# A change to a kernel

A Trainium2 kernel in Tile for eight cores. Each change is traced through the code before it is run; then its result is given, and at the end why.

## The inputs

From the reference program:

~~~python
D_MODEL = 1024
BATCH = 1
SEQ = 1024
DEPTH = 1
CTX_LEN = 256
GRID_W = 64
HEAD_DIM = 64
BRANCH_WIDTH = 512
N_BRANCH = 3
A_HEADS = 8
A_KV_HEADS = 2
WINDOW = 128
B_HEADS = 8
B_KV_HEADS = 2
C_HEADS = 4
C_DK = 128
C_DV = 128
CHUNK = 64
BLOCK = 128
D_FF = 2816
CONV_W = 3
ROPE_THETA = 10000.0
AXIS_ROPE_DIM = HEAD_DIM // 2
N_MOD = 6
EPS = 1e-6
NEG_BIG = -1e30
PROJ_SIZES = (A_HEADS * HEAD_DIM, A_KV_HEADS * HEAD_DIM, A_KV_HEADS * HEAD_DIM,
              B_HEADS * HEAD_DIM, B_KV_HEADS * HEAD_DIM, B_KV_HEADS * HEAD_DIM,
              C_HEADS * C_DK, C_HEADS * C_DK, C_HEADS * C_DK, C_HEADS * C_DV, C_HEADS * C_DV,
              N_BRANCH * D_MODEL)
PROJ_WIDTH = sum(PROJ_SIZES)
kernel_name = 'hybrid_gated_swa_axial_hgrn2_dit'
_drawn_inputs = setup_float32
def setup_float32(seed: int = 0) -> dict:
    key = jax.random.key(0)
    ks = jax.random.split(key, 22)
    nrm = lambda k, shape, s: jax.random.normal(k, shape, jnp.float32) * s
    L = DEPTH
    return {
        'x': nrm(ks[0], (BATCH, SEQ, D_MODEL), 1.0),
        'c': nrm(ks[1], (BATCH, D_MODEL), 1.0),
        'ctx': nrm(ks[2], (BATCH, CTX_LEN, D_MODEL), 1.0),
        'c_ctx': nrm(ks[3], (D_MODEL,), 1.0),
        'w_mod': nrm(ks[4], (L, D_MODEL, N_MOD * D_MODEL), 0.5 * D_MODEL ** -0.5),
        'b_mod': nrm(ks[5], (L, N_MOD * D_MODEL), 0.02),
        'norm_mix': 1.0 + nrm(ks[6], (L, D_MODEL), 0.05),
        'norm_ffn': 1.0 + nrm(ks[7], (L, D_MODEL), 0.05),
        'w_in': nrm(ks[8], (L, D_MODEL, PROJ_WIDTH), D_MODEL ** -0.5),
        'sink_a': nrm(ks[9], (L, A_HEADS), 0.5),
        'qn_b': 1.0 + nrm(ks[10], (L, HEAD_DIM), 0.05),
        'kn_b': 1.0 + nrm(ks[11], (L, HEAD_DIM), 0.05),
        'lb_fwd': nrm(ks[12], (L, C_HEADS * C_DK), 1.0),
        'lb_bwd': nrm(ks[13], (L, C_HEADS * C_DK), 1.0),
        'gn_c': 1.0 + nrm(ks[14], (L, C_DV), 0.05),
        'w_branch': nrm(ks[15], (L, N_BRANCH, BRANCH_WIDTH, D_MODEL), BRANCH_WIDTH ** -0.5),
        'w_out': nrm(ks[16], (L, D_MODEL, D_MODEL), D_MODEL ** -0.5),
        'w_up': nrm(ks[17], (L, D_MODEL, 2 * D_FF), D_MODEL ** -0.5),
        'w_dw': nrm(ks[18], (L, CONV_W, 2 * D_FF), CONV_W ** -0.5),
        'b_dw': nrm(ks[19], (L, 2 * D_FF), 0.02),
        'w_down': nrm(ks[20], (L, D_FF, D_MODEL), D_FF ** -0.5),
        'norm_final': 1.0 + nrm(ks[21], (D_MODEL,), 0.05),
    }
def setup_float32(seed=0):
    import zlib
    import numpy as np
    out = dict(_drawn_inputs(seed))
    spreads = {}
    factors = {'ctx': 4.834,
     'b_mod': 2.888,
     'norm_mix': 6.753,
     'norm_ffn': 3.6,
     'sink_a': 8.0,
     'qn_b': 8.0,
     'kn_b': 8.0,
     'gn_c': 8.0,
     'b_dw': 22.115}
    for name, (base, spread) in spreads.items():
        noise = np.random.default_rng([zlib.crc32(name.encode()), seed]).standard_normal(out[name].shape)
        drawn = base * np.exp(spread * noise) if base else spread * noise
        out[name] = jnp.asarray(drawn.astype(out[name].dtype))
    for name, factor in factors.items():
        out[name] = (out[name] * factor).astype(out[name].dtype)
    return out
def setup_inputs():
    return {k: jnp.asarray(v).astype(jnp.bfloat16) for k, v in setup_float32(0).items()}
~~~

## The kernel

This version passes the check below. Parts that the changes do not touch are left out, as marked.

~~~python
import numpy as np
import ml_dtypes
from contextlib import ExitStack
from concourse import mybir
import concourse.bass as bass
from concourse.libnrt import PhysicalAddress, logical_to_physical_core_id, get_dma_mask_from_physical
BF = mybir.dt.bfloat16
F32 = mybir.dt.float32
I32 = mybir.dt.int32
U8 = mybir.dt.uint8
AF = mybir.ActivationFunctionType
OP = mybir.AluOpType
AX = mybir.AxisListType
G8 = [list(range(8))]
EPS = 1e-6
def input_shard_spec():
    ax = ("core_a", "core_b", "hbm")
    return {"x": (None, ax, None), "ctx": (None, ax, None)}
def _tables():
    p = np.arange(128)
    ident = (p[:, None] == p[None, :]).astype(np.float32)
    anti = (p[:, None] + p[None, :] == 127).astype(np.float32)
# ... lines 23 to 26 left out
    B = 1
# ... lines 28 to 47 left out
def kernel(tc, ins, outs):
    with ExitStack() as es:
        _body(tc, ins, outs, es)
def _body(tc, ins, outs, es):
    nc = tc.nc
    T, SP = nc.tensor, nc.sync
# ... lines 54 to 57 left out
        def __init__(self, eng):
            self.eng = eng
        def __getattr__(self, n):
            f = getattr(self.eng, n)
            if n not in names:
                return f
            def g(*a, **k):
                i = f(*a, **k)
                return tc.keep_in_program_order(i) if hold[0] else i
            return g
    V, A, P = InOrder(nc.vector), InOrder(nc.scalar), InOrder(nc.gpsimd)
    act, tt, ts, stt = A.activation, V.tensor_tensor, V.tensor_scalar, V.scalar_tensor_tensor
    strict = [True]
    def pin(i):
        return tc.keep_in_program_order(i) if strict[0] else i
    def ptt(*a):
        return tc.keep_in_program_order(P.tensor_tensor(*a))
    def mm(*a, **k):
        return pin(T.matmul(*a, **k))
    def tr(*a):
        return pin(T.transpose(*a))
    def run(g, n=None):
        while n is None or n > 0:
            if next(g, 0) == 0:
                return
            n = None if n is None else n - 1
# ... lines 84 to 91 left out
    ps = es.enter_context(tc.psum_pool(name="ps", bufs=4))
    pa = es.enter_context(tc.psum_pool(name="pa", bufs=2))
    def pst(shape, dt=F32):
        return ps.tile(shape, dt, name="mm")
    def psh(shape, dt=F32):
        return pa.tile(shape, dt, name="hg")
    slots = {"KT": "s0", "Sall": "s3", "qhp": "s3", "mg": "s3", "xo": "s3", "fB": "s18", "xm": "s19", "X0": "s18", "X1": "s0", "X3": "s5",
             "E": "s19", "dSl": "s19", "Rm": "s17", "mr": "s17", "pay": "s5", "tg": "s5", "mgb": "s6", "qf": "s6",
             "mT": "s7", "kh2": "s7", "mgb1": "s8", "xmb": "s8", "gch": "s40", "dgm": "s40", "kh0": "s8", "h2T": "s9", "sc": "s9", "kls": "s11", "ch": "s11", "ob0": "s11", "ob1": "s15",
             "osend": "s12", "payc": "s12", "xhT": "s13", "vct": "s30", "kcs": "s30", "Kp": "s31", "yc": "s31", "kc": "s32", "VAl": "s32", "kl": "s15", "Sb": "s14", "gc": "s13", "xh": "s18", "cx": "s3", "junk0": "s14", "junk": "s14", "gfin": "s22",
             "qT0": "s20", "qT1": "s21", "kh1": "s22", "kh3": "s23"}
    def sb(shape, dt, name):
        return cp.tile(shape, dt, name=name, tag="t" + slots.get(name, "_" + name))
    KT = sb([128, 10, 4, 192], BF, "KT")
    VV = sb([128, 10, 4, 65], BF, "VV")
# ... lines 107 to 126 left out
    def send(i, dst, src, pat):
        kind = "rearrange" if "S f" in pat.split("->")[0] or "S e" in pat.split("->")[0] else "repeat"
        return i, dst, cc.remote_dma_broadcast_einops(dst, src, remote_sem=cc.sems[i], **{kind: pat})
    def wait(t_):
        cc.wait_inc(cc.sems[t_[0]], t_[2], acquire=[t_[1]])
    A2A, AG = "R p S f -> S p R f", "R p f -> S p R f"
    xt = sb([128, 1024], BF, "xt")
    cx = sb([32, 1024], BF, "cx")
    rows = sb([64, 128], BF, "rows")
    cbf = sb([128, 384], BF, "cbf")
    ident, anti, ones = cbf[:, 0:128], cbf[:, 128:256], cbf[:, 256:384]
    def rowload(eng, i, nm, n):
        src = ins[nm][:] if nm == "c_ctx" else ins[nm][0]
        eng.dma_start(out=rows[i:i + n], in_=src.rearrange("(a b) -> a b", b=128))
# ... lines 141 to 144 left out
    A.dma_start(out=xt[:], in_=ins["x"][0])
    P.dma_start(out=cx[:], in_=ins["ctx"][0])
    rowload(P, 0, "norm_mix", 8)
    rowload(P, 8, "norm_ffn", 8)
# ... lines 149 to 154 left out
    def wload(parts, shape=(128, 8, 512), w=None):
        w = wp.tile(list(shape), BF, name="w") if w is None else w
        for o, i in parts:
            dst = o(w)
            h = max(1, dst.shape[1] // 2)
            for lo, hi in ((0, h), (h, dst.shape[1])) if dst.shape[1] > 1 and len(parts) == 1 else ((0, dst.shape[1]),):
                ins_ = SP.dma_start(out=dst[:, lo:hi], in_=i[:, lo:hi])
                loads.append(ins_)
                if gate:
                    tc.add_manual_dep(ins_.ins, gate[0].ins.name, mybir.DependencyInfo(mybir.DependencyClass.Sync, mybir.DependencyReason.DATA), reason="halo first")
                if len(loads) > 3:
                    tc.add_manual_dep(ins_.ins, loads[-4].ins.name, mybir.DependencyInfo(mybir.DependencyClass.Sync, mybir.DependencyReason.DATA), reason="pace")
# ... lines 167 to 178 left out
    def later(out, in_):
        small.append(lambda: SP.dma_start(out=out, in_=in_))
# ... lines 181 to 189 left out
    def win(c0):
        return wload([(lambda w: w[:], w_in[:, :, c0:c0 + 512])])
# ... lines 192 to 213 left out
    def rstd_of(*a):
        h, hold[0] = hold[0], False
        r = rstd_(*a)
        hold[0] = h
        return r
    def rstd_(ss, n, name, np_=None, w=None):
        np_, w = np_ or ss.shape[0], w or ss.shape[1]
        def t_(sfx, dt=F32):
            return tp.tile([128, w], dt, name="r%d%s" % (w, sfx))[0:np_]
# ... lines 223 to 242 left out
    def rstd_sq(ss, name):
        t = sb([128, 2], F32, name)
        V.reduce_sum(t[:, 0:1], ss[:], axis=AX.X)
        act(t[:, 1:2], t[:, 0:1], AF.Sqrt, scale=1.0 / 1024, bias=epst[:])
        V.reciprocal(t[:, 0:1], t[:, 1:2])
        return t[:, 0:1]
# ... lines 249 to 255 left out
    def gather(dst, src, pat, **kw):
        pairs = [(dst, src)] if not isinstance(dst, list) else list(zip(dst, src))
        with tc.collective(replica_groups=G8, shared_outs=[d for d, _ in pairs], sems=len(pairs)) as cc:
            ns = [cc.remote_dma_broadcast_einops(d, s, remote_sem=r, **{kw.get("kind", "repeat"): pat}) for (d, s), r in zip(pairs, cc.sems)]
            for (d, s), r, n in zip(pairs, cc.sems, ns):
                cc.wait_inc(r, n, acquire=[d])
    def pms(*a):
        tc.keep_in_program_order(P.memset(*a))
# ... lines 264 to 268 left out
    E = sb([128, 8, 128], F32, "E")
# ... lines 270 to 294 left out
    ssc = sb([32, 1], F32, "ssc")
    act(junk[0:32], cx[:], AF.Square, accum_out=ssc[:])
    rx = rstd_of(ssx, 1024, "rx")
    rc = rstd_of(ssc, 1024, "rc")
    xh = sb([128, 1024], BF, "xh")
    ts(xh[:], xt[:], rx, None, OP.mult)
    ch = sb([32, 1024], BF, "ch")
    ts(ch[:], cx[:], rc, None, OP.mult)
    xp = pst([128, 8, 128], BF)
    for k in range(8):
# ... lines 305 to 316 left out
    tt(mods[:], mod_g[:].rearrange("p r (i c) -> p (r i) c", c=2), vecT[:, 16:32].unsqueeze(2).broadcast_to([128, 16, 2]), OP.add)
    s1 = sb([128, 8, 2], F32, "s1")
    stt(s1[:], mods[:, 8:16], 1.0, vecT[:, 0:8].unsqueeze(2).broadcast_to([128, 8, 2]), OP.add, OP.mult)
    hT = sb([128, 8, 160], BF, "hT")
    for k in range(8):
        ts(hT[:, k, 0:128], xhT[:, k, 0:128], s1[:, k, 0:1], mods[:, k, 0:1], OP.mult, OP.add)
        if k % 2:
            act(hT[:, k, 128:160], xhT[:, k, 128:160], AF.Identity, bias=mods[:, k, 1:2], scale=s1[:, k, 1:2])
        else:
            ts(hT[:, k, 128:160], xhT[:, k, 128:160], s1[:, k, 1:2], mods[:, k, 1:2], OP.mult, OP.add)
    zqs, qbs = {}, {}
    def qproj(br, w):
        z = pa.tile([128, 512], F32, name="acc")
        for k in range(8):
            mm(z[:], lhsT=hT[:, k, 0:128], rhs=w[:, k, :], start=k == 0, stop=k == 7)
        zqs[br] = z
    def qfin(br):
        rt = P.tensor_tensor if br == 0 else tt
        z = zqs[br]
        qn = tp.tile([128, 512], F32, name="qn", bufs=1)
# ... lines 337 to 343 left out
        qb = tp.tile([128, 8, 64], BF, name="qb", bufs=3)
# ... lines 345 to 347 left out
        a_ = tp.tile([128, 8, 64], F32, name="dg", bufs=1)
        b_ = tp.tile([128, 8, 64], F32, name="rpa", bufs=1)
        sw = src.rearrange("p h (a b) -> p h a b", b=2)[:, :, :, ::-1]
        rt(a_[:], src, tab[:, 0].unsqueeze(1).broadcast_to([128, 8, 64]), OP.mult)
        yield 1
        rt(b_[:].rearrange("p h (a b) -> p h a b", b=2), sw, tab[:, 1].rearrange("p (a b) -> p a b", b=2).unsqueeze(1).broadcast_to([128, 8, 32, 2]), OP.mult)
        yield 1
        rt(qb[:], a_[:], b_[:], OP.add)
        yield 1
    def qtrans(br, qb):
        qp = pst([64, 8, 128], BF)
        for h in range(8):
            tr(qp[:, h], qb[:, h], ident)
        act(qTs[br][0:64], qp[:], AF.Copy)
    def ssum64(src, n, np_):
        sq = tp.tile([128, 512], F32, name="sq", bufs=1)
        act(sq[0:np_, 0:n * 64], src, AF.Square)
        ss = tp.tile([128, 8], F32, name="ss8")
        V.reduce_sum(ss[0:np_, 0:n], sq[0:np_, 0:n * 64].rearrange("p (a b) -> p a b", b=64), axis=AX.X)
        return ss
    def fproj(dr, w):
        for h in range(4):
# ... lines 370 to 372 left out
            th = tp.tile([128, 160], F32, name="thf")
# ... lines 374 to 380 left out
    kvp = pa.tile([128, 512], F32, name="acc")
    for k in range(8):
        mm(kvp[:], lhsT=hT[:, k, 0:128], rhs=wkv[:, k, :], start=k == 0, stop=k == 7)
    kvc = pa.tile([128, 512], F32, name="acc")
# ... lines 385 to 396 left out
    for t_, i in ((tq, 0), (tk, 1)):
        sw = qkn[:, i].rearrange("p (a b) -> p a b", b=2)[:, :, ::-1]
        tc.keep_in_program_order(P.tensor_tensor(t_[:, 1, 0], t_[:, 0, 0], qkn[:, i], OP.mult))
        tc.keep_in_program_order(P.tensor_tensor(t_[:, 1, 1].rearrange("p (a b) -> p a b", b=2), t_[:, 0, 1].rearrange("p (a b) -> p a b", b=2), sw, OP.mult))
    for t_ in aug:
        pms(t_, 0.0)
# ... lines 403 to 406 left out
    ka = tp.tile([128, 256], F32, name="ka", bufs=1)
    act(ka[:, 0:128], kvp[:, 0:128], AF.Copy)
    sq = tp.tile([128, 512], F32, name="sq", bufs=1)
# ... lines 410 to 416 left out
    rpa = tp.tile([128, 512], F32, name="rpa", bufs=1)
    rpb = tp.tile([128, 512], F32, name="rpb", bufs=1)
# ... lines 419 to 428 left out
    kcn = tp.tile([128, 512], F32, name="qn", bufs=1)
# ... lines 430 to 433 left out
    n0 = send(0, Rf, payF, A2A)
    Kp = sb([64, 4, 192], BF, "Kp")
    kt = pst([64, 4, 128], BF)
    for i in range(4):
        tr(kt[:, i], kk[:, i], ident)
    act(Kp[:, :, 0:128], kt[:], AF.Copy)
    kt = pst([64, 8, 32], BF)
    for i in range(8):
        tr(kt[:, i], kc[:, i], ident[0:32, 0:32])
    act(Kp[:, :, 128:160], kt[:, 0:4], AF.Copy)
    act(Kp[:, :, 160:192], kt[:, 4:8], AF.Copy)
    n3 = send(3, kvdst[0], Kp[:].rearrange("p a b -> p (a b)"), AG)
    n4 = send(4, kvdst[1], Vp[:].rearrange("p a b -> p (a b)"), AG)
    qhp = sb([128, 4, 8, 64], BF, "qhp")
    fB = sb([128, 7, 8, 64], BF, "fB")
    kl = sb([128, 8, 128], BF, "kl")
    kcx = sb([128, 8, 32], BF, "kcx")
    dirv = V.snap(pid_v % 2)
# ... lines 452 to 456 left out
    def cqp():
        for h in range(4):
            z = pst([128, 128])
            for k in range(8):
                mm(z[:], lhsT=wcq[:, k, h * 128:(h + 1) * 128], rhs=hT[:, k, 0:128], start=k == 0, stop=k == 7)
            th = tp.tile([128, 160], F32, name="thf")
            act(th[:, 0:128], z[:], AF.Tanh, scale=0.5)
            stt(pqv[:, 2 * h, 0:128], th[:, 0:128], 1.0, z[:], OP.add, OP.mult)
            V.tensor_copy(pqv[:, 2 * h + 1, 0:128], pqv[:, 2 * h, 0:128][:, ::-1])
    def ci1():
        z = pst([128, 512])
        for k in range(8):
            mm(z[:], lhsT=hT[:, k, 0:128], rhs=wci[:, k, :], start=k == 0, stop=k == 7)
        act(pay2[:, :, 0, 128:256], z[:].rearrange("p (h e) -> p h e", h=4), AF.Copy, scale=0.5)
    def ci2():
        z = pst([128, 512])
        mm(z[:], lhsT=anti, rhs=pay2[:, :, 0, 128:256], start=True, stop=True)
        act(pay2[:, :, 1, 128:256], z[:].rearrange("p (h e) -> p h e", h=4), AF.Copy)
        ns[1] = send(1, Rqv32, payQV, A2A)
    def ci3():
        z2 = pst([128, 512])
        for k in range(8):
            mm(z2[0:32], lhsT=hT[:, k, 128:160], rhs=wci[:, k, :], start=k == 0, stop=k == 7)
        act(payc2[:, :, 0], z2[0:32].rearrange("p (h e) -> p h e", h=4), AF.Copy, scale=0.5)
    def ci4():
        z2 = pst([128, 512])
        mm(z2[0:32], lhsT=anti[0:32, 96:128], rhs=payc2[:, :, 0], start=True, stop=True)
        act(payc2[:, :, 1], z2[0:32].rearrange("p (h e) -> p h e", h=4), AF.Copy)
        ns[2] = send(2, Rc[:], payc[:], A2A)
    kx, zl, S0s = {}, {}, []
    def lv(li):
        B = 1 << (li - 1)
        nb = 128 // (2 * B)
        v5 = lambda t_: t_.rearrange("p s (b h t) -> p s b h t", b=nb, h=2)
        return B, nb, v5, v5(Fl), v5(E[:])
    def f_init():
        wait(n0)
        ts(E[:], Fl, -1.0, 1.0, OP.mult, OP.add)
        act(kl[:], Fl, AF.Copy, scale=-1.0, bias=1.0)
    def f_k(li, on_pool=False):
        B, nb, v5, f5, k5 = lv(li)
        if B == 1:
            kx[li] = kl[:]
        else:
            kx[li] = kh[li % 4][:]
# ... lines 502 to 508 left out
    def f_f(li):
        B, nb, v5, f5, k5 = lv(li)
        if nb > 1:
            tt(f5[:, :, :, 1], f5[:, :, :, 1], f5[:, :, :, 0, B - 1:B].broadcast_to([128, 8, nb, B]), OP.mult)
        else:
            tt(f5[:, :, 0, 1], f5[:, :, 0, 1], f5[:, :, 0, 0, B - 1:B].broadcast_to([128, 8, B]), OP.mult)
    def q_lv(li):
        B, nb, v5, f5, k5 = lv(li)
        pk = lambda t_: t_.rearrange("p s (b t) -> p s b t", b=nb)
        tt(pk(qhp[:, li % 4]), v5(qv)[:, :, :, 1], pk(fB[:, li - 1]), OP.mult)
    def s_lv(li):
        kx_, qx = (kl[:], qv) if li == 0 else (kx[li], qhp[:, li % 4])
        if li < 6:
            n = 16 if li else 32
# ... lines 523 to 550 left out
    def sc_diag():
        for b in range(4):
            c = slice(32 * b, 32 * b + 32)
            P.tensor_copy(sc[c, :, c], sct[c])
# ... lines 555 to 557 left out
    def k_last():
        act(kh[0][:], E[:], AF.Copy)
    def q_last():
        P.tensor_tensor(qf[:], qv, Fl, OP.mult)
    def k_tr():
        kp_ = pst([128, 8, 128], BF)
        for s in range(8):
            tr(kp_[:, s], kh[0][:, s], ident)
        act(kls[:], kp_[:], AF.Copy)
    def d_s():
        for hf in range(2):
            z = pst([128, 4, 128])
            for s in range(4):
                mm(z[:, s], lhsT=kls[:, hf * 4 + s], rhs=vv[:, hf * 4 + s], start=True, stop=True)
            V.tensor_copy(dSl[:, hf * 4:hf * 4 + 4], z[:])
# ... lines 573 to 603 left out
    Sb = sb([128, 8, 128], BF, "Sb")
    def scan():
        V.tensor_copy(Sall[:, bass.ds(order[0], 1)], S0s[0][:].unsqueeze(1))
        for i in range(7):
            d, d1 = order[i], order[i + 1]
            stt(Sall[:, bass.ds(d1, 1)].rearrange("p a b -> p (a b)"), Sall[:, bass.ds(d, 1)].rearrange("p a b -> p (a b)"),
                Fl[:, bass.ds(d, 1), 127:128].rearrange("p a b -> p (a b)"), dSl[:, bass.ds(d, 1)].rearrange("p a b -> p (a b)"), OP.mult, OP.add)
        act(Sb[:, 0:4], Sall[:, 0:4], AF.Copy)
        V.tensor_copy(Sb[:, 4:8], Sall[:, 4:8])
    def o_out():
        for hf in range(2):
            z = pst([128, 4, 128])
            for s in range(4):
                sl = hf * 4 + s
                mm(z[:, s], lhsT=sc[:, sl], rhs=vv[:, sl], start=True, stop=False)
                mm(z[:, s], lhsT=qf[:, sl], rhs=Sb[:, sl], start=False, stop=True)
            act(osend[:, hf * 4:hf * 4 + 4], z[:], AF.Copy)
# ... lines 621 to 624 left out
    def attn_k():
        P.tensor_copy(kcl[0:64], KT[0:64, 1:9, :, 128:160].rearrange("p r a b -> p a r b"))
        P.tensor_copy(vct[:], KT[0:64, 1:9, :, 160:192].rearrange("p r a b -> p a r b"))
    def attn_v():
        vps = pst([128, 2, 4, 64], BF)
        for j in range(2):
            for i in range(4):
                tr(vps[:, j, i], vct[:, i, 4 * j:4 * j + 4].rearrange("p a b -> p (a b)"), ident[0:64, 0:64])
        act(Vc[:, :, :, 0:64], vps[:], AF.Copy)
    pv = V.snap(pid_v + 0)
    def attn_l():
        for g in range(2):
            V.tensor_copy(KAl[0:64, g], KT[0:64, bass.ds(pv, 3), g, 0:128])
        V.tensor_copy(VAl[:], VV[:, bass.ds(pv, 3), 0:2, :])
# ... lines 639 to 674 left out
    def x_gen(br, g):
# ... lines 676 to 684 left out
        y = pa.tile([128, 4, 65], F32, name="acc")
# ... lines 686 to 693 left out
        def scores(c):
            kx, vx, mk = chunks[c]
            z = pst([128, 4, 128])
            mm(z[:], lhsT=kx, rhs=qT[:, 4 * g:4 * g + 4], start=True, stop=mk is None)
            if mk is not None:
                mm(z[:], lhsT=mk, rhs=ident.unsqueeze(1).broadcast_to([128, 4, 128]), start=False, stop=True)
            pt = tp.tile([128, 4, 128], BF, name="pt", bufs=3)
            act(pt[:], z[:], AF.Exp)
            zs.append(pt)
# ... lines 703 to 708 left out
            for i in range(4):
                mm(y[:, i], lhsT=zs[c][:, i], rhs=chunks[c][1], start=(c == 0 and i == 0), stop=(c == n - 1 and i == 3), skip_group_check=True)
        den = tp.tile([128, 4], F32, name="den")
        if br == 0:
            tt(den[:], y[:, :, 64], esk[:, 4 * g:4 * g + 4], OP.add)
        else:
            V.tensor_copy(den[:], y[:, :, 64])
        rin = tp.tile([128, 4], F32, name="rin")
        V.reciprocal(rin[:], den[:])
        tt(yall[br][:, g * 256:(g + 1) * 256].rearrange("p (h d) -> p h d", h=4), y[:, :, 0:64], rin[:].unsqueeze(2).broadcast_to([128, 4, 64]), OP.mult)
    gc = sb([128, 512], F32, "gc")
    tg = sb([128, 6, 512], BF, "tg")
    gch = sb([128, 128], F32, "gch")
    tc.keep_in_program_order(P.tensor_scalar(gch[:], gnr[:], 0.5, None, OP.mult))
    def gates():
        for n_, i in enumerate((-1, 4, 5, 2, 3, 0, 1)):
            w = wcg if i < 0 else wgt[i]
            z = pa.tile([128, 512], F32, name="acc") if n_ < 3 else pst([128, 512])
            for k in range(8):
                mm(z[:], lhsT=hT[:, k, 0:128], rhs=w[:, k, :], start=k == 0, stop=k == 7)
                if k == 3:
                    yield 1
            if i >= 0:
                act(tg[:, i], z[:], AF.Tanh, scale=0.5)
            else:
                th = tp.tile([128, 512], F32, name="sq", bufs=1)
                act(th[:], z[:], AF.Tanh, scale=0.5)
                stt(gc[:], th[:], 1.0, z[:], OP.add, OP.mult)
                gcv = gc[:].rearrange("p (h e) -> p h e", h=4)
                P.tensor_tensor(gcv, gcv, gch[:].unsqueeze(1).broadcast_to([128, 4, 128]), OP.mult)
            yield 1
    mod2 = sb([128, 32], F32, "mod2")
    s4 = sb([128, 8], F32, "s4")
    mod_s2 = sb([128, 4], F32, "mod_s2")
    dwT = sb([128, 4, 44], F32, "dwT")
    def mod_a():
        mp = pst([128, 4])
        for i in range(4):
            for k in range(8):
                mm(mp[:, i:i + 1], lhsT=wm25[:, k, i * 128:(i + 1) * 128], rhs=scT[:, 0, k:k + 1], start=k == 0, stop=k == 7)
        V.tensor_copy(mod_s2[:], mp[:])
        ns[6] = send(6, mod_g2[:], mod_s2[:], AG)
    def mod_b():
        tt(mod2[:], mod_g2[:].rearrange("p a b -> p (a b)"), vecT[:, 32:64], OP.add)
        stt(s4[:], mod2[:, 16:24], 1.0, vecT[:, 8:16], OP.add, OP.mult)
    def ffn_v():
        for i in range(2):
            z = pst([128, 88], BF)
            tr(z[:], dwr[i][:], ident[0:88, 0:88])
            act(dwT[:, 2 * i:2 * i + 2].rearrange("p a b -> p (a b)"), z[:], AF.Copy)
        P.tensor_scalar(dwT[:, :, 0:22], dwT[:, :, 0:22], 0.5, None, OP.mult)
    mrs = []
    def rows_():
        mr = sb([128, 1536], F32, "mr")
        mrs.append(mr)
        m2b = mr[:, 1024:1536].bitcast(BF)
        for name, col0, scale in ((0, 0, 0.5), (1, 24, 1.0)):
            dg = tp.tile([128, 8, 128], BF, name="dg", bufs=1)
            P.tensor_tensor(dg[:], ident.unsqueeze(1).broadcast_to([128, 8, 128]), mod2[:, col0:col0 + 8].unsqueeze(2).broadcast_to([128, 8, 128]), OP.mult)
            yield 1
            for j in range(2):
                z = pst([128, 512])
                mm(z[:], lhsT=ones, rhs=dg[:, 4 * j:4 * j + 4].rearrange("p a b -> p (a b)"), start=True, stop=True)
                act((mr if name else m2b)[:, j * 512:(j + 1) * 512], z[:], AF.Copy, scale=scale)
            yield 1
    wbr, wout = [], []
    wupv = ins["w_up"][0].rearrange("(k p) n -> p k n", p=128)
    wdv = ins["w_down"][0].rearrange("(k p) d -> p k d", p=128)
    fw = {}
    def ffw(nm, n_, w=None):
        if (nm, n_) not in fw:
            if nm == "U":
                fw[nm, n_] = wload([(lambda w: w[:, :, 0:256], wupv[:, :, n_ * 256:n_ * 256 + 256]),
                                    (lambda w: w[:, :, 256:512], wupv[:, :, 2816 + n_ * 256:2816 + n_ * 256 + 256])], (128, 8, 512), w)
            else:
                m = min(4, 22 - 4 * n_)
                fw[nm, n_] = wload([(lambda w: w[:, 0:m, :], wdv[:, 4 * n_:4 * n_ + m, :])], (128, 4, 1024), w)
        return fw[nm, n_]
    def wx(i):
        if i == 0:
            ffw("U", 0, sb([128, 8, 512], BF, "X0"))
        elif i == 1:
            for n_ in (("D", 0), ("U", 1), ("U", 2)):
                ffw(*n_)
        elif i == 2:
            x1 = sb([128, 2, 4096], BF, "X1")
            ffw("D", 1, x1[:, 0].rearrange("p (a b) -> p a b", a=4))
            ffw("U", 3, x1[:, 1].rearrange("p (a b) -> p a b", a=8))
        elif i == 3:
            ffw("U", 4)
        elif i == 4:
            ffw("D", 2)
        elif i == 5:
            ffw("U", 5, sb([128, 8, 512], BF, "X3"))
    def wl():
        for n in (2, 1, 0):
            wbr.append(wload([(lambda w: w[:], ins["w_branch"][0, n].rearrange("(k p) d -> p k d", p=128))], (128, 4, 1024)))
        wo = ins["w_out"][0].rearrange("(k p) d -> p k d", p=128)
        for j in range(2):
            wout.append(wload([(lambda w: w[:], wo[:, 4 * j:4 * j + 4, :])], (128, 4, 1024)))
    yc = sb([128, 512], BF, "yc")
    def yc_():
        zo = pst([128, 512])
        ov = orecv[:].rearrange("p (h d) e -> p h d e", d=2)
        mm(zo[:].rearrange("p (h e) -> p h e", h=4), lhsT=ident, rhs=ov[:, :, 0], start=True, stop=False)
        mm(zo[:].rearrange("p (h e) -> p h e", h=4), lhsT=anti, rhs=ov[:, :, 1], start=False, stop=True)
        osq = tp.tile([128, 512], F32, name="sq", bufs=1)
        act(osq[:], zo[:], AF.Square)
        sso = sb([128, 4], F32, "sso")
        V.reduce_sum(sso[:], osq[:].rearrange("p (h e) -> p h e", h=4), axis=AX.X)
        yg = tp.tile([128, 512], F32, name="rpa", bufs=1)
        tt(yg[:], zo[:], gc[:], OP.mult)
        ro = rstd_of(sso, 128, "ro")
        yield 1
        tt(yc[:].rearrange("p (h e) -> p h e", h=4), yg[:].rearrange("p (h e) -> p h e", h=4), ro.unsqueeze(2).broadcast_to([128, 4, 128]), OP.mult)
    mg = sb([128, 1024], F32, "mg")
    mgb1 = sb([128, 1024], BF, "mgb1")
    mgb = sb([128, 1024], BF, "mgb")
    def scale_out(i):
        w = wout[i // 2][:, 2 * (i % 2):2 * (i % 2) + 2]
        m2b = mrs[0][:, 1024:1536].bitcast(BF)
        tt(w, w, m2b.unsqueeze(1).broadcast_to([128, 2, 1024]), OP.mult)
    def merge(i, n, y):
        yp = pst([128, 4, 128], BF)
        for k in range(4):
            tr(yp[:, k], y[:, k * 128:(k + 1) * 128], ident)
        yT = tp.tile([128, 4, 128], BF, name="yT")
        act(yT[:], yp[:], AF.Copy)
        yield 1
        for j in range(2):
            z = pst([128, 512])
            for k in range(4):
                mm(z[:], lhsT=yT[:, k], rhs=wbr[i][:, k, j * 512:(j + 1) * 512], start=k == 0, stop=k == 3)
            sl = slice(j * 512, (j + 1) * 512)
            if i == 0:
                stt(mg[:, sl], tg[:, 2 * n + j], 1.0, z[:], OP.add, OP.mult)
            else:
                tmp = tp.tile([128, 512], F32, name="rpb", bufs=1)
                stt(tmp[:], tg[:, 2 * n + j], 1.0, z[:], OP.add, OP.mult)
                P.tensor_tensor(mgb1[:, sl], mg[:, sl], tmp[:], OP.add)
            yield 1
    zout = []
    def warm(n, z):
        for _ in range(n):
            mm(z[:, 0:512], lhsT=ident, rhs=xt[:, 0:512], start=True, stop=True)
    def merge_a():
        zz = [psh([128, 512]) for _ in range(2)]
        yTs = []
        for h in range(2):
            yp = (pa.tile([128, 2, 128], BF, name="acc") if h else pst([128, 2, 128], BF))
            for k in range(2):
                tr(yp[:, k], yall[0][:, (2 * h + k) * 128:(2 * h + k + 1) * 128], ident)
            yT = tp.tile([128, 2, 128], BF, name="yT")
            act(yT[:], yp[:], AF.Copy)
            if h == 0:
                yield 1
                act(warmq[:, 0:1], epst[:], AF.Sqrt)
            else:
                mts = [pst([128, 4, 128]) for _ in range(2)]
                for i in range(8):
                    mm(mts[i // 4][:, i % 4], lhsT=mgb1[:, i * 128:(i + 1) * 128], rhs=ident, start=i % 4 == 0, stop=False, skip_group_check=True)
                zout.extend(mts + [pst([128, 512]), pst([128, 256])])
                for j in range(2):
                    mm(zout[2 + j][:], lhsT=ident, rhs=xt[:, (0, 512)[j]:(512, 768)[j]], start=True, stop=False)
            for j in range(2):
                for k in range(2):
                    mm(zz[j][:], lhsT=yT[:, k], rhs=wbr[2][:, 2 * h + k, j * 512:(j + 1) * 512], start=h + k == 0, stop=h + k == 2)
                if h == 1:
                    sl = slice(j * 512, (j + 1) * 512)
                    stt(mgb[:, sl], tg[:, j], 1.0, zz[j][:], OP.add, OP.mult)
            yield 1
    mk = {}
    def lazy(nm):
        mk_ = {"s0": lambda: s_gen(1, 0), "s1": lambda: s_gen(1, 1), "s2": lambda: s_gen(0, 0), "s3": lambda: s_gen(0, 1),
               "x0": lambda: x_gen(1, 0), "x1": lambda: x_gen(1, 1), "x2": lambda: x_gen(0, 0), "x3": lambda: x_gen(0, 1),
               "cx": ctx_gen, "g": gates, "yc": yc_, "rw": rows_, "m0": lambda: merge(0, 2, yc), "m1": lambda: merge(1, 1, yall[1]), "m2": merge_a}
        if nm in mk_ and nm not in mk:
            mk[nm] = mk_[nm]()
        return mk.get(nm)
    def osnd():
        wait(send(7, orecv[:], osend[:], "R p S f -> S p R f"))
    def step(t_):
        nm = t_.split(":")[0]
        ar = int(t_.split(":")[1]) if ":" in t_ else None
        if lazy(nm) is not None:
            run(mk[nm], ar or 1)
        elif nm in ("K", "Kp"):
            f_k(ar, nm == "Kp")
        elif nm == "QP":
            qproj(ar, (waq, wbq)[ar])
            mk["q%d" % ar] = qfin(ar)
        elif nm == "QT":
            qtrans(ar, qbs[ar])
        elif nm == "W":
            wait({0: n0, 3: n3, 4: n4}.get(ar) or ns[ar])
        else:
            f_ = {"cq": cqp, "c1": ci1, "c2": ci2, "c3": ci3, "c4": ci4, "F0": f_init, "F": f_f, "Q": q_lv, "L": s_lv, "E": e_lv, "dg": sc_diag, "kl": k_last,
                  "ql": q_last, "kt": k_tr, "dS": d_s, "scan": scan, "o": o_out, "osnd": osnd, "ak": attn_k, "av": attn_v, "al": attn_l,
                  "sw": scale_out, "ma": mod_a, "mb": mod_b, "fv": ffn_v, "wl": wl, "wx": wx}[nm]
            f_() if ar is None else f_(ar)
    seq = """QP:1 cq q1 F0 K:1 c1 F:1 q1 c2 q1:3 W:3 W:4 ak c3 K:2 F:2 QT:1 c4 QP:0 K:3 q0 F:3 W:1 W:2 s0 Kp:4 Q:1 L:0 Q:2 L:1 E:0 F:4 s0 g Kp:5 L:2 E:1 Q:3 g s0 L:3 E:2 F:5 Kp:6 Q:4 g s0 L:4 E:3 F:6 K:7 Q:5 g s0 L:5 E:4 F:7 kl cx ql q0:3 Q:6 g s0 L:6 E:5 Q:7 wx:0 g s0 L:7 s0 av E:6 E:7 s0:9 kt g s1 x0 s1 x0 g dg s1 x0 dS s1 x0 g cx s1 x0 QT:0 s1 x0 cx s1 x0 s1:9 scan x0 g x0 ma al x0 g s2 x0 s2 o osnd x0 g x0:9 x1 s2 x1 s2 x1 g s2 x1 s2:9 x1 s3 g:2 wl wx:1 x1 s3 x1 W:6 mb s3 x1 s3 rw x1 yc s3:9 x1 rw x1 rw yc x1 fv rw x1 x2 x1:9 sw:0 wx:2 m0 x2 sw:1 m0 x2 m0 wx:3 sw:2 x2 m1 x2 sw:3 m1 x2:9 x3 m1 wx:4 x3 m2 x3 x3:9 m2:9 wx:5"""
    for t_ in seq.split():
        step(t_)
    m5r = mrs[0][:, 0:1024]
    gfin = sb([128, 1024], BF, "gfin")
    A.dma_start(out=gfin[:], in_=ins["norm_final"][:].unsqueeze(0).broadcast_to([128, 1024]))
    junk = sb([128, 1024], BF, "junk")
    mT = sb([128, 8, 128], BF, "mT")
    xm = sb([128, 1024], F32, "xm")
    ssm = sb([128, 4], F32, "ssm")
    mts = zout[0:2]
    zq = [zout[2], zout[3], psh([128, 256])]
    cols = [slice(0, 512), slice(512, 768), slice(768, 1024)]
    wz = pa.tile([128, 512], F32, name="acc")
    mm(zq[2][:], lhsT=ident, rhs=xt[:, cols[2]], start=True, stop=False)
    warm(1, wz)
    for h in range(2):
        for k in range(4):
            mm(mts[h][:, k], lhsT=mgb[:, (4 * h + k) * 128:(4 * h + k + 1) * 128], rhs=ident, start=False, stop=k == 3, skip_group_check=True)
        act(mT[:, 4 * h:4 * h + 4], mts[h][:], AF.Copy)
    warm(1, wz)
    xmb = sb([128, 1024], BF, "xmb")
    for j, c in enumerate(cols):
        for k in range(8):
            mm(zq[j][:], lhsT=mT[:, k], rhs=wout[k // 4][:, k % 4, c], start=False, stop=k == 7)
        if j == 0:
            V.tensor_copy(xm[:, c], zq[0][:])
            act(junk[:, c], xm[:, c], AF.Square, accum_out=ssm[:, 0:1])
            V.tensor_copy(xmb[:, c], xm[:, c])
        else:
            act(junk[:, c], zq[j][:], AF.Square, accum_out=ssm[:, j:j + 1])
            if j == 1:
                V.tensor_copy(xmb[:, c], zq[j][:])
    warm(5, wz)
    rmt = sb([128, 2], F32, "rm")
    V.reduce_sum(rmt[:, 0:1], ssm[:, 0:3], axis=AX.X)
    V.tensor_copy(xmb[:, cols[2]], zq[2][:])
    act(rmt[:, 1:2], rmt[:, 0:1], AF.Sqrt, scale=1.0 / 1024, bias=epst[:])
    act(warmq[:, 0:1], epst[:], AF.Tanh)
    V.reciprocal(rmt[:, 0:1], rmt[:, 1:2])
    dgm = sb([128, 128], BF, "dgm")
    ts(dgm[:], ident, rmt[:, 0:1], None, OP.mult)
    h2T = sb([128, 8, 130], BF, "h2T")
    zh = pst([128, 8, 2])
    for k in range(8):
        mm(zh[:, k], lhsT=xmb[:, k * 128:(k + 1) * 128], rhs=dgm[:, 0:128:127], start=True, stop=True)
    hps = [pst([128, 4, 128]) for _ in range(2)]
    for k in range(8):
        mm(hps[k // 4][:, k % 4], lhsT=xmb[:, k * 128:(k + 1) * 128], rhs=dgm[:], start=True, stop=True)
    hal_s = sb([128, 2, 8], BF, "hal_s")
    zt = sb([128, 8, 2], F32, "zt")
    tt(zt[:], zh[:], s4[:].unsqueeze(2).broadcast_to([128, 8, 2]), OP.mult)
    tt(hal_s[:].rearrange("p c k -> p k c"), zt[:], mod2[:, 8:16].unsqueeze(2).broadcast_to([128, 8, 2]), OP.add)
    wait(send(8, hald, hal_s[:].rearrange("p a b -> p (a b)"), AG))
    gate.append(cc.last_trigger)
    for k in range(4):
        ts(h2T[:, k + 4, 1:129], hps[1][:, k], s4[:, k + 4:k + 5], mod2[:, 12 + k:13 + k], OP.mult, OP.add)
        act(h2T[:, k, 1:129], hps[0][:, k], AF.Identity, bias=mod2[:, 8 + k:9 + k], scale=s4[:, k:k + 1])
    for j in (1, 2):
        act(xm[:, cols[j]], zq[j][:], AF.Copy)
    warm(5, wz)
    ces.close()
    pv2 = V.snap(pid_v + 2)
    V.tensor_copy(h2T[:, :, 0], hal[:, bass.ds(pv, 1), 1].rearrange("p a b -> p (a b)"))
    V.tensor_copy(h2T[:, :, 129], hal[:, bass.ds(pv2, 1), 0].rearrange("p a b -> p (a b)"))
    dn = [pa.tile([128, 512], F32, name="acc") for _ in range(2)]
    st = {}
    def up(i):
        wu = ffw("U", i // 2)
        if i % 4 == 0:
            ffw("D", i // 4)
        us = [psh([128, 130]), pst([128, 130])]
        if i:
            mid(i - 1)
        cv = tp.tile([128, 2, 128], F32, name="pt", bufs=3)
        cv2 = tp.tile([128, 2, 128], F32, name="qb", bufs=3)
        for a in (1, 0):
            for k in range(8):
                mm(us[a][:], lhsT=wu[:, k, a * 256 + (i % 2) * 128:a * 256 + (i % 2) * 128 + 128], rhs=h2T[:, k, :], start=k == 0, stop=k == 7)
        for a in (1, 0):
            c = a * 22 + i
            act(cv[:, a], us[a][:, 1:129], AF.Identity, bias=dwT[:, 3, c:c + 1], scale=dwT[:, 1, c:c + 1])
            stt(cv2[:, a], us[a][:, 0:128], dwT[:, 0, c:c + 1], cv[:, a], OP.mult, OP.add)
            stt(cv[:, a], us[a][:, 2:130], dwT[:, 2, c:c + 1], cv2[:, a], OP.mult, OP.add)
        st[i] = cv
        tg_ = tp.tile([128, 128], F32, name="tgf", bufs=3)
        act(tg_[:], cv[:, 1], AF.Tanh, scale=0.5)
        st[i] = (cv, tg_)
    def mid(i):
        cv, tg_ = st[i]
        sg = tp.tile([128, 128], F32, name="sgf", bufs=3)
        stt(sg[:], tg_[:], 1.0, cv[:, 1], OP.add, OP.mult)
        ab = tp.tile([128, 128], BF, name="ab", bufs=3)
        (P.tensor_tensor if i < 21 else tt)(ab[:], sg[:], cv[:, 0], OP.mult)
        st[i] = ab
    def down(i):
        for j in range(2):
            mm(dn[j][:], lhsT=st[i][:], rhs=fw["D", i // 4][:, i % 4, j * 512:(j + 1) * 512], start=i == 0, stop=i == 21)
    for i in range(22):
        up(i)
        if 2 <= i < 20:
            down(i - 2)
    act(warmq[:, 1:2], epst[:], AF.Sqrt)
    down(18)
    down(19)
    mid(21)
    pieces = [slice(0, 256), slice(256, 512), slice(512, 1024)]
    evs = [wp.tile([128, 4, 1024], BF, name="w") for _ in range(2)]
    fcc = es.enter_context(tc.collective(replica_groups=G8, shared_outs=[e[:] for e in evs], sems=6))
    pieces = [slice(0, 256), slice(256, 512), slice(512, 1024)]
    parts = [(par, pieces[j], j, slice(0, pieces[j].stop - pieces[j].start)) for par, j in ((1, 0), (1, 1), (0, 0), (1, 2), (0, 1), (0, 2))]
    down(20)
    down(21)
    hold[0] = strict[0] = False
    xo = sb([128, 1024], F32, "xo")
    xg = sb([128, 256], F32, "xg")
    sso2 = sb([128, 4], F32, "sso2")
    q4 = [slice(q * 256, q * 256 + 256) for q in range(4)]
    hold[0] = True
    for q in range(4):
        tt(xo[:, q4[q]], dn[q // 2][:, (q % 2) * 256:(q % 2) * 256 + 256], m5r[:, q4[q]], OP.mult)
        if q < 2:
            P.tensor_tensor(xo[:, q4[q]], xo[:, q4[q]], xm[:, q4[q]], OP.add)
        else:
            tt(xo[:, q4[q]], xo[:, q4[q]], xm[:, q4[q]], OP.add)
    P.tensor_tensor(xg[:], xo[:, q4[1]], gfin[:, q4[1]], OP.mult)
    for q in (0, 2, 1):
        act(junk[:, q4[q]], xo[:, q4[q]], AF.Square, accum_out=sso2[:, q:q + 1])
    stt(junk[:, q4[3]], xo[:, q4[3]], 1.0, xo[:, q4[3]], OP.mult, OP.mult, accum_out=sso2[:, 3:4])
    rf = rstd_sq(sso2, "rf")
    ob = [sb([128, p_.stop - p_.start], BF, "ob%d" % j) for j, p_ in enumerate(pieces)]
    stt(ob[0][:], xo[:, q4[0]], rf, gfin[:, q4[0]], OP.mult, OP.mult)
    act(ob[1][:], xg[:], AF.Copy, scale=rf)
    stt(ob[2][:], xo[:, 512:1024], rf, gfin[:, 512:1024], OP.mult, OP.mult)
    hold[0] = False
    ov = outs[0][0].rearrange("(r p) d -> p r d", p=128)
    for arm in tc.SwitchCoreId([mybir.EngineType.Pool, mybir.EngineType.SP], n=512):
        rank = arm.logical % 8
        root = PhysicalAddress.from_phys(logical_to_physical_core_id(arm.logical - rank, arm.node_id_4), node_id=arm.node_id_4)
        core = [logical_to_physical_core_id(arm.logical - rank + r_, arm.node_id_4) for r_ in range(8)]
        mask = [get_dma_mask_from_physical(c, core[0]) for c in core]
        if rank:
            for i, (par, cols, j, part) in enumerate(parts):
                if par == rank % 2:
                    fcc.remote_dma(evs[par][:, rank // 2, cols], ob[j][:, part], remote_sem=fcc.sems[i], pid=root.pnc, routing_id=root.rid,
                                   dma_engine_mask=mask[rank])
        else:
            fcc.wait_entry_barrier(synchronizes=[])
            for j, p_ in enumerate(pieces):
                SP.dma_start(out=ov[:, 0, p_], in_=ob[j][:])
            for i, (par, cols, j, part) in enumerate(parts):
                lo = 1 - par
                got = evs[par][:, lo:4, cols]
                fcc.wait_inc(fcc.sems[i], sum(m.bit_count() for m in mask[2 * lo + par::2]), acquire=[got])
                SP.dma_start(out=ov[:, 2 * lo + par::2, cols], in_=got)
~~~

## The check

Each version is built for the chip and then run in the instruction-level simulator with its race detector on. The run must end, and the outputs must be finite and agree with the reference within bounds. A version can fail by a data race, a semaphore race, a deadlock, NaN or inf, wrong values, a read of memory that it has not written, or a refusal by the build. The simulator fills memory that was never written with NaN and refuses most reads of bytes that still belong to an earlier tile. Tile gives a tile its slot at its first write; tiles of one tag take their slots in the order in which the code first writes them, while other ready work may be reordered; a deadlock over slots is found when the kernel is built.

## Change 1, to the kernel above

~~~diff
--- before.py
+++ after.py
@@ -906,7 +906,7 @@
                   "ql": q_last, "kt": k_tr, "dS": d_s, "scan": scan, "o": o_out, "osnd": osnd, "ak": attn_k, "av": attn_v, "al": attn_l,
                   "sw": scale_out, "ma": mod_a, "mb": mod_b, "fv": ffn_v, "wl": wl, "wx": wx}[nm]
             f_() if ar is None else f_(ar)
-    seq = """QP:1 cq q1 F0 K:1 c1 F:1 q1 c2 q1:3 W:3 W:4 ak c3 K:2 F:2 QT:1 c4 QP:0 K:3 q0 F:3 W:1 W:2 s0 Kp:4 Q:1 L:0 Q:2 L:1 E:0 F:4 s0 g Kp:5 L:2 E:1 Q:3 g s0 L:3 E:2 F:5 Kp:6 Q:4 g s0 L:4 E:3 F:6 K:7 Q:5 g s0 L:5 E:4 F:7 kl cx ql q0:3 Q:6 g s0 L:6 E:5 Q:7 wx:0 g s0 L:7 s0 av E:6 E:7 s0:9 kt g s1 x0 s1 x0 g dg s1 x0 dS s1 x0 g cx s1 x0 QT:0 s1 x0 cx s1 x0 s1:9 scan x0 g x0 ma al x0 g s2 x0 s2 o osnd x0 g x0:9 x1 s2 x1 s2 x1 g s2 x1 s2:9 x1 s3 g:2 wl wx:1 x1 s3 x1 W:6 mb s3 x1 s3 rw x1 yc s3:9 x1 rw x1 rw yc x1 fv rw x1 x2 x1:9 sw:0 wx:2 m0 x2 sw:1 m0 x2 m0 wx:3 sw:2 x2 m1 x2 sw:3 m1 x2:9 x3 m1 wx:4 x3 m2 x3 x3:9 m2:9 wx:5"""
+    seq = """QP:1 cq q1 F0 K:1 c1 F:1 q1 c2 q1:3 W:3 W:4 ak c3 K:2 F:2 QT:1 c4 QP:0 K:3 q0 F:3 W:1 W:2 s0 Kp:4 Q:1 L:0 Q:2 L:1 E:0 F:4 s0 g Kp:5 L:2 E:1 Q:3 g s0 L:3 E:2 F:5 Kp:6 Q:4 g s0 L:4 E:3 F:6 K:7 Q:5 g s0 L:5 E:4 F:7 kl cx ql q0:3 Q:6 g s0 L:6 E:5 Q:7 wx:0 g s0 L:7 s0 av E:6 E:7 s0:9 kt g s1 x0 s1 x0 g dg s1 x0 dS s1 x0 g cx s1 x0 QT:0 s1 x0 cx s1 x0 s1:9 scan x0 g x0 ma al x0 g s2 x0 s2 o osnd x0 g x0:9 x1 s2 x1 s2 x1 g s2 x1 s2:9 x1 s3 g:2 wl wx:1 x1 s3 x1 W:6 mb s3 x1 s3 s3:9 x1 rw x1 rw x1 yc rw yc x1 fv rw x1 x2 x1:9 sw:0 wx:2 m0 x2 sw:1 m0 x2 m0 wx:3 sw:2 x2 m1 x2 sw:3 m1 x2:9 x3 m1 wx:4 x3 m2 x3 m2:9 x3:9 wx:5"""
     for t_ in seq.split():
         step(t_)
     m5r = mrs[0][:, 0:1024]
~~~

### Trace

1. The diff changes only `seq`, in two places.
 - Hunk part a: `s3 rw x1 yc s3:9 x1 rw x1 rw yc` becomes `s3 s3:9 x1 rw x1 rw x1 yc rw yc`. It moves `rows_` (tags `dg`, `mr`, PSUM `mm`) and `yc_` (tags `sq`, `rpa`, PSUM `mm`).
 - Hunk part b: `x3 x3:9 m2:9 wx:5` becomes `x3 m2:9 x3:9 wx:5`. It moves the rest of `merge_a` ahead of the rest of `x_gen(0, 1)` (PSUM `mm`, `acc`, `hg`; `yall[0]`, `mgb`).

2. Part a, counts. `rw` runs four times before and after, `yc` twice, single `x1` five times from here to `x1:9`. `rows_` has four yields: `dg` for name 0, its two matmuls, `dg` for name 1, its two matmuls. All matmul sections still run before `fv`/`sw:0` or shortly around them: the fourth `rw` stays after `fv`. `sw:0` needs `m2b`, written by the second `rw`, which is still earlier.

3. Part a, slots. Does a moved tile wait on something later? `yc_` writes `zo`, `osq`, `sso`, `yg`, and its second step reads only `yg` and `ro`. Between the two steps there is now one `rw`, which touches `dg`, or the `mm` tag inside one step. `zo` is read within the first step and then free. `mr` shares `s17` with `Rm` and is still first written after `W:6 mb`. `mod2` is written by `mb` before the first `rw`. `orecv` is waited for in `osnd`, far earlier. The body of `s_gen` is left out, but s3 is now merely completed sooner. The printed lines show no fault here.

4. Part b, splitting `merge_a` by its yields.
 - Call 1 (`m2`): `yp` for h=0, transposes of `yall[0][:, 0:256]`, `yT`, first yield.
 - Call 2: Sqrt warm, `zz[j]` matmuls for k=0,1, yield.
 - Call 3: h=1, `yp = pa.tile(..., name="acc")`, transposes of `yall[0][:, 256:512]`, then `mts` (two `pst`) and two more `pst` in `zout`, all four written here; `zz` finish, `mgb`.
 So `m2:9` performs calls 2 and 3.

5. Who writes `yall[0][:, 256:512]`? With g=1, the last line of `x_gen` does: `tt(yall[br][:, g * 256:(g + 1) * 256]...`. That is `x3`, and only on its final resume. Has `x3` finished after its three single steps? The chunk loop's yields are left out. The printed window tile `KAl` takes three blocks and the context is 256 rows, two blocks of 128, so about five chunks. The sibling `x2` gets five single steps plus `x2:9`, and `x0` a dozen plus `x0:9` for its longer list. Three steps finishing five chunks does not fit that spacing, so the write most likely lies in `x3:9`, now after the read.

6. Consequence for data: the transposes for h=1 would read the half of `yall[0]` that nothing has written. The later `tt` would only be ordered behind the read as an overwrite. That is a read of unwritten bytes, met in simulation.

7. PSUM `mm` slots. `ps` has `bufs=4`, one tag. Call 3 writes `mts[0]`, `mts[1]`, `zout[2]`, `zout[3]`: slots 4 of 4. When are they released? `mts[h]` is released by `act(mT[:, 4 * h:4 * h + 4], mts[h][:], AF.Copy)`, in the tail, after the tail's `mm(mts[h][:, k], lhsT=mgb...)`. `zout[2]` and `zout[3]` are read later still.

8. Does `x3:9` need an `mm` slot? `scores(c)` does `z = pst([128, 4, 128])`, written by `mm(z[:], lhsT=kx, ...)`. Any score chunk left after three steps asks for a fifth slot. In the previous order all of x3's scores came first, so the four slots were free.

9. Can the tail run ahead to free a slot? `mm` is `pin(T.matmul(...))` with `strict[0]` still True, so matmuls keep program order. The score matmul precedes the tail's `mts` matmuls, yet it waits for a slot only those matmuls can lead to freeing. That is a cycle: score waits for `mts[0]` release, release waits for a matmul behind the score. The build finds slot deadlocks.

10. Can the hidden lookahead avoid it? `pt` has three buffers, so a lookahead of two could have issued all five scores by step three; then only step 6 would remain. With lookahead one, or a yield after the first score, at least one score is left. `acc` itself fits: x3's `y` and `yp` are two tiles.

11. Forecast: part a is expected to hold. Part b breaks on either branch unless x3 ends in three steps. The slot cycle is met first, at build; the unwritten `yall[0]` half ranks second. A deadlock is expected.

Verdict before the run: it deadlocks (chance of passing: 4 in 100).

### Result

The version deadlocked.

~~~text
concourse.bass_interp.DeadlockException: Deadlock detected!
Tile mm_1823 (needed by I-1824, InstMatmult from kernel.py::76) is waiting for a slot of tag 'mm' (without tag= or offset=, a tile's tag is its name) of pool 'ps' (bufs=4); all of that tag's slots are held by mm_1803, mm_1804, mm_1813, mm_1814.
If the tiles on a line above must be live at the same time, raise bufs= for their tag or give some of them another tag.
Core 0, ins I-1826, InstActivation from kernel.py::65 deadlocked waiting for instruction I-1824, InstMatmult from kernel.py::76 to complete in instruction I-1826
Core 0, ins I-1827, InstMatmult from kernel.py::76 deadlocked waiting for instruction I-1824, InstMatmult from kernel.py::76 to start in instruction I-1827
Core 0, ins I-1828, InstMatmult from kernel.py::76 deadlocked waiting for instruction I-1827, InstMatmult from kernel.py::76 to start in instruction I-1828
Core 0, ins I-1832, InstMatmult from kernel.py::76 deadlocked waiting for instruction I-1830, InstMatmult from concourse/ke
~~~

## Trying a fix

Step 9 found this cycle: mm_1803, mm_1804, mm_1813 and mm_1814 are the four accumulators of `merge_a`, and mm_1823, written by I-1824, is likely a leftover score. The rest of the message is cut. A repair must finish `x3` before `m2:9`; part a stays.

~~~diff
--- before.py
+++ after.py
@@ -907,5 +907,5 @@
                   "sw": scale_out, "ma": mod_a, "mb": mod_b, "fv": ffn_v, "wl": wl, "wx": wx}[nm]
             f_() if ar is None else f_(ar)
-    seq = """QP:1 cq q1 F0 K:1 c1 F:1 q1 c2 q1:3 W:3 W:4 ak c3 K:2 F:2 QT:1 c4 QP:0 K:3 q0 F:3 W:1 W:2 s0 Kp:4 Q:1 L:0 Q:2 L:1 E:0 F:4 s0 g Kp:5 L:2 E:1 Q:3 g s0 L:3 E:2 F:5 Kp:6 Q:4 g s0 L:4 E:3 F:6 K:7 Q:5 g s0 L:5 E:4 F:7 kl cx ql q0:3 Q:6 g s0 L:6 E:5 Q:7 wx:0 g s0 L:7 s0 av E:6 E:7 s0:9 kt g s1 x0 s1 x0 g dg s1 x0 dS s1 x0 g cx s1 x0 QT:0 s1 x0 cx s1 x0 s1:9 scan x0 g x0 ma al x0 g s2 x0 s2 o osnd x0 g x0:9 x1 s2 x1 s2 x1 g s2 x1 s2:9 x1 s3 g:2 wl wx:1 x1 s3 x1 W:6 mb s3 x1 s3 s3:9 x1 rw x1 rw x1 yc rw yc x1 fv rw x1 x2 x1:9 sw:0 wx:2 m0 x2 sw:1 m0 x2 m0 wx:3 sw:2 x2 m1 x2 sw:3 m1 x2:9 x3 m1 wx:4 x3 m2 x3 m2:9 x3:9 wx:5"""
+    seq = """QP:1 cq q1 F0 K:1 c1 F:1 q1 c2 q1:3 W:3 W:4 ak c3 K:2 F:2 QT:1 c4 QP:0 K:3 q0 F:3 W:1 W:2 s0 Kp:4 Q:1 L:0 Q:2 L:1 E:0 F:4 s0 g Kp:5 L:2 E:1 Q:3 g s0 L:3 E:2 F:5 Kp:6 Q:4 g s0 L:4 E:3 F:6 K:7 Q:5 g s0 L:5 E:4 F:7 kl cx ql q0:3 Q:6 g s0 L:6 E:5 Q:7 wx:0 g s0 L:7 s0 av E:6 E:7 s0:9 kt g s1 x0 s1 x0 g dg s1 x0 dS s1 x0 g cx s1 x0 QT:0 s1 x0 cx s1 x0 s1:9 scan x0 g x0 ma al x0 g s2 x0 s2 o osnd x0 g x0:9 x1 s2 x1 s2 x1 g s2 x1 s2:9 x1 s3 g:2 wl wx:1 x1 s3 x1 W:6 mb s3 x1 s3 s3:9 x1 rw x1 rw x1 yc rw yc x1 fv rw x1 x2 x1:9 sw:0 wx:2 m0 x2 sw:1 m0 x2 m0 wx:3 sw:2 x2 m1 x2 sw:3 m1 x2:9 x3 m1 wx:4 x3 m2 x3 x3:9 m2:9 wx:5"""
     for t_ in seq.split():
         step(t_)
~~~

With `x3:9` first, the remaining scores take and free their `mm` slots before `merge_a` keeps all four, and `yall[0][:, 256:512]` is written before its transposes. No tile or byte is added. The remaining risk is part a, which the deadlock hid: `s3:9` moves ahead of `rw` and `yc` past two more `rw`. Its printed tiles are read within short steps, so only the left-out body of `s_gen` leaves doubt. Chance of passing: 93 in 100.

The patched version passed the check.

The patch passes and cures the fault for the check, though it was not run on a chip. Part a now holds in a run. Part b is given up whole; a smaller advance of `m2` was not tried. The forecast's "past two more `rw`" is false: `s3:9` passes one `rw`, one `x1` and one `yc`, and the first `yc` comes after one more `rw` than before. The score was a guess at left-out lines.

## Why change 1 failed

The rule comes from the code and the message: a slot is freed only after its tile's last access, and pinned matmuls cannot overtake each other. Before the change, `x3:9` stood ahead of `m2:9`, so every score of `x_gen(0, 1)` had taken and freed its slot before `merge_a` opened four tiles that stay live into the tail. The order in `seq` was the only protection.

On a chip. The build stops while the instructions are being ordered, so no program exists and nothing reaches a chip.

The trace in hindsight. The forecast of the trace was right, by the real cause. Steps 7 to 9 decided it, and they hold.

Recounted: three single `x3`, five single `x2`, twelve single `x0`, four `rw`, and two `yc` all stand.

Step 1 lists `mr` as a tag; `sb` takes the tag from `slots`, which puts `mr` on `s17`, as step 3 has it.

Step 5's chunk count and step 10's lookahead rested on the left-out lines of `x_gen`. The failing and the passing version differ only in the order of `x3:9` and `m2:9`, so the deadlock shows that `x3` still needed an `mm` slot after its three single steps. In the printed lines of `x_gen` only `scores` takes such a tile; how many scores were left is not shown.

The second fault, transposes of `yall[0][:, 256:512]` before `x3` writes it, was not run: the build stopped first. The patched version does not have it, since `x3:9` precedes `m2:9`. Step 3's finding on part a was open when the build stopped; the patched version keeps part a and passes, which bears it out.

To carry over. When generator steps are reordered, count the tiles of each shared tag that a moved step leaves open. If they fill all of its `bufs`, check whether any later step needs a slot of that tag ahead of the instructions that release them, where a fixed program order or a dependency keeps those instructions behind it.
